# A change to a kernel

A Trainium2 kernel in Tile for eight cores. Each change is traced through the code before it is run; then its result is given, and at the end why.

## The inputs

From the reference program:

~~~python
D_MODEL = 1024
BATCH = 1
SEQ = 2048
DEPTH = 1
DIFF_HEADS = 4
DIFF_QK_DIM = 64
DIFF_V_DIM = 2 * DIFF_QK_DIM
DIFF_WIDTH = DIFF_HEADS * DIFF_V_DIM
RET_HEADS = 8
RET_QK_DIM = 64
RET_V_DIM = 64
RET_WIDTH = RET_HEADS * RET_V_DIM
MIX_WIDTH = DIFF_WIDTH + RET_WIDTH
D_FF = 4 * D_MODEL
Q_BLOCK = 128
RET_CHUNK = 128
NORM_EPS = 1e-6
IN_SIZES = (DIFF_HEADS * 2 * DIFF_QK_DIM, DIFF_HEADS * 2 * DIFF_QK_DIM, DIFF_WIDTH,
            RET_HEADS * RET_QK_DIM, RET_HEADS * RET_QK_DIM, RET_WIDTH, RET_WIDTH)
IN_WIDTH = sum(IN_SIZES)
kernel_name = 'hybrid_diffattn_retention_encoder'
_drawn_inputs = setup_float32
def setup_float32(seed: int = 0) -> dict:
    key = jax.random.key(0)
    ks = jax.random.split(key, 17)
    def nrm(k, shape, scale):
        return jax.random.normal(k, shape, jnp.float32) * scale
    base_decay = jnp.log(2.0 ** (5.0 + jnp.arange(RET_HEADS, dtype=jnp.float32)) - 1.0)
    return {
        'x': nrm(ks[0], (BATCH, SEQ, D_MODEL), 1.0),
        'norm1_g': 1.0 + nrm(ks[1], (DEPTH, D_MODEL), 0.02),
        'w_in': nrm(ks[2], (DEPTH, D_MODEL, IN_WIDTH), D_MODEL ** -0.5),
        'q_norm_g': 1.0 + nrm(ks[3], (DEPTH, DIFF_QK_DIM), 0.02),
        'k_norm_g': 1.0 + nrm(ks[4], (DEPTH, DIFF_QK_DIM), 0.02),
        'lambda_q1': nrm(ks[5], (DEPTH, DIFF_HEADS, DIFF_QK_DIM), 0.1),
        'lambda_k1': nrm(ks[6], (DEPTH, DIFF_HEADS, DIFF_QK_DIM), 0.1),
        'lambda_q2': nrm(ks[7], (DEPTH, DIFF_HEADS, DIFF_QK_DIM), 0.1),
        'lambda_k2': nrm(ks[8], (DEPTH, DIFF_HEADS, DIFF_QK_DIM), 0.1),
        'diff_out_g': 1.0 + nrm(ks[9], (DEPTH, DIFF_WIDTH), 0.02),
        'ret_decay_fwd': base_decay + nrm(ks[10], (DEPTH, RET_HEADS), 0.05),
        'ret_decay_bwd': base_decay + nrm(ks[11], (DEPTH, RET_HEADS), 0.05),
        'ret_gn_g': 1.0 + nrm(ks[12], (DEPTH, RET_WIDTH), 0.02),
        'w_out': nrm(ks[13], (DEPTH, MIX_WIDTH, D_MODEL), MIX_WIDTH ** -0.5),
        'norm2_g': 1.0 + nrm(ks[14], (DEPTH, D_MODEL), 0.02),
        'w_mlp1': nrm(ks[15], (DEPTH, D_MODEL, D_FF), D_MODEL ** -0.5),
        'w_mlp2': nrm(ks[16], (DEPTH, D_FF, D_MODEL), D_FF ** -0.5),
    }
def setup_float32(seed=0):
    import zlib
    import numpy as np
    out = dict(_drawn_inputs(seed))
    spreads = {}
    factors = {'q_norm_g': 5.002,
     'k_norm_g': 6.311,
     'diff_out_g': 5.731,
     'ret_gn_g': 7.799,
     'norm2_g': 3.509}
    for name, (base, spread) in spreads.items():
        noise = np.random.default_rng([zlib.crc32(name.encode()), seed]).standard_normal(out[name].shape)
        drawn = base * np.exp(spread * noise) if base else spread * noise
        out[name] = jnp.asarray(drawn.astype(out[name].dtype))
    for name, factor in factors.items():
        out[name] = (out[name] * factor).astype(out[name].dtype)
    return out
def setup_inputs():
    return {k: jnp.asarray(v).astype(jnp.bfloat16) for k, v in setup_float32(0).items()}
~~~

## The kernel

This version passes the check below. Parts that the changes do not touch are left out, as marked.

~~~python
import numpy as np
import concourse.bass as bass
import concourse.tile as tile
from concourse import mybir
F32 = mybir.dt.float32
F16 = mybir.dt.float16
BF = mybir.dt.bfloat16
ACT = mybir.ActivationFunctionType
# ... lines 9 to 14 stand in the diff
def _tables():
    p = np.arange(128)[:, None]
    v = np.arange(3968)[None, :]
    dist = -np.abs(p + 128 - (v - 1792)).astype(np.float16)
    core = np.zeros((8, 128, 48), np.float32)
    cross = core[:, :, :32].reshape(8, 128, 2, 2, 8)
    for c in range(8):
        for r in range(8):
            cross[c, :, 0, 0, r] = 256.0 * (c - r - 1) if r < c else 0.0
            cross[c, :, 0, 1, r] = 0.0 if r < c else -30000.0
            cross[c, :, 1, 0, r] = 256.0 * (r - c - 1) if r > c else 0.0
            cross[c, :, 1, 1, r] = 0.0 if r > c else -30000.0
    core[:, :, :32] = cross.reshape(8, 128, 32)
# ... lines 28 to 34 left out
    core[:, :, 32:40] = rows.reshape(1, 128, 8)
    core[:, :, 40:48] = 2.0 ** np.repeat(np.arange(4), 2)
    rel = (np.arange(384)[None, :] - p - 128).astype(np.float16)
    toep = np.concatenate([np.maximum(rel, 0), np.maximum(-rel, 0)], 1).astype(np.float16)
    ident = np.eye(128, dtype=np.float16)
    return dist, core.reshape(8 * 128, 48), toep, ident
def kernel(tc, ins, outs):
# ... lines 42 to 46 left out
    toep_d = nc.inline_tensor(toep_np, name="toep_tab")
    id_d = nc.inline_tensor(id_np, name="id_tab")
    x = ins["x"]
    w_in, w_out, w1d, w2d = ins["w_in"], ins["w_out"], ins["w_mlp1"], ins["w_mlp2"]
    slopes = [2.0 ** (-2 * (h + 1)) for h in range(4)]
    V_ = nc.vector
    A_ = nc.scalar
    T_ = nc.tensor
    G_ = nc.gpsimd
    E = mybir.EngineType
    from contextlib import ExitStack
# ... lines 58 to 71 stand in the diff
        A_.preload_act_table_set("natural_log_exp_and_others")
        EPSB = per.tile([128, 1], F32, name="epsb")
# ... lines 74 to 79 stand in the diff
            wt = wp.tile([128, 4096], BF, tag="w", name="w")
            (eng or nc.sync).dma_start(out=wt[:].rearrange("p (k n) -> p k n", k=src.shape[1]), in_=src)
            return wt[:].rearrange("p (k n) -> p k n", k=src.shape[1])
        def win_block(b, eng=None):
            return load_w(w_in[0].rearrange("(k p) n -> p k n", p=128)[:, :, b * 512:(b + 1) * 512], eng)
        def bcast_load(name, n, pool, eng=None):
            tl = pool.tile([128, n], BF, name=name + "_b", bufs=1)
            (eng or nc.sync).dma_start(out=tl[:], in_=ins[name][0:1, :].to_broadcast([128, n]))
            return tl
        xs = [per.tile([128, 1024], BF, name=f"x{t}") for t in range(2)]
        nc.sync.dma_start(out=xs[0][:], in_=x[0, 0:128, :])
# ... lines 91 to 97 stand in the diff
        G_.dma_start(out=core[:], in_=core_d[bass.ds(pid * 128, 128), :])
        wk = win_block(1)
        dec = pj.tile([128, 2, 8], BF, name="dec", bufs=1)
        nc.sync.dma_start(out=dec[:, 0, :], in_=ins["ret_decay_fwd"][0:1, :].to_broadcast([128, 8]))
        nc.sync.dma_start(out=dec[:, 1, :], in_=ins["ret_decay_bwd"][0:1, :].to_broadcast([128, 8]))
        toep = pj.tile([128, 768], F16, name="toep", bufs=1)
        nc.sync.dma_start(out=toep[:], in_=toep_d[:, :])
        wv = win_block(2)
        qn = bcast_load("q_norm_g", 64, pj)
        kn = bcast_load("k_norm_g", 64, pj)
        wq = win_block(0)
        wrk = win_block(4)
        wrv = win_block(5)
        def wo_block(d, eng=None):
            return load_w(w_out[0].rearrange("(k p) n -> p k n", p=128)[:, :, d * 512:(d + 1) * 512], eng)
        def w1_block(j, eng=None):
            return load_w(w1d[0].rearrange("(k p) n -> p k n", p=128)[:, :, j * 512:(j + 1) * 512], eng)
        def w2_block(j):
            return load_w(w2d[0].rearrange("(k p) n -> p k n", p=128)[:, 4 * j:4 * j + 4, :])
# ... lines 117 to 136 stand in the diff
        idb = per.tile([128, 128], BF, name="idb")
        V_.tensor_copy(idb[:], id16[:])
        lg = att.tile([128, 2, 8], F32, name="lg")
        ab = pj.tile([128, 16], F32, name="ab", bufs=1)
        decf = dec[:].rearrange("p a h -> p (a h)")
        lgf = lg[:].rearrange("p a h -> p (a h)")
        V_.scalar_tensor_tensor(ab[:], decf, -1.0, decf, OP.mult, OP.max)
        A_.activation(ab[:], ab[:], ACT.Exp, scale=-1.0)
        A_.activation(ab[:], ab[:], ACT.Ln, bias=1.0)
        V_.scalar_tensor_tensor(lgf, decf, 0.0, ab[:], OP.min, OP.subtract)
        def project_t(ps, w, t, ks=range(8)):
            for k in ks:
# ... lines 149 to 155 stand in the diff
            l1 = pj.tile([128, 8], F32, name="ql1")
            rs = pj.tile([128, 8], F32, name="qrs")
            rsqrt(rs[:], ss[:], 64, l1[:])
            nh = pj.tile([128, 8, 64], F16, name="qnh", tag="b1k", bufs=4)
            pv = ps[:, t, :].rearrange("p (g d) -> p g d", g=8)
            if gain is None:
# ... lines 162 to 173 stand in the diff
        KT = att.tile([128, 8, 1024], F16, name="KT")
        V = att.tile([128, 8, 1024], BF, name="V")
        ST = att.tile([128, 8, 512], BF, name="ST")
        cc_cm = tc.collective(replica_groups=GROUP, shared_outs=[KT[:], V[:], ST[:]], sems=3)
# ... lines 178 to 245 stand in the diff
            A_.mul(rk[:], psrk[:, t, :], 0.125)
            for d in range(2):
# ... lines 248 to 418 stand in the diff
            rsqrt(rs[:], ssqs[t][:], 128, l1[:])
            return rs
        def close_b(t, rs):
            V_.tensor_scalar(rs[:], rs[:], 0.8, None, OP.mult)
            for h in range(4):
                V_.scalar_tensor_tensor(mixs[t][:, h * 128:(h + 1) * 128], avs[t][:, h, :], rs[:, h:h + 1],
                                        gd[:, h * 128:(h + 1) * 128], OP.mult, OP.mult)
        hn2 = [None, None]
        def op_T(t):
            pt = psx([128, 8, 128], BF, "ptm")
            for k in range(8):
                T_.transpose(pt[:, k, :], mixs[t][:, k * 128:(k + 1) * 128], idb[:])
            return pt
        def op_e(t, pt, pool):
            mT = pool.tile([128, 8, 128], BF, name="mT", tag="o2k")
# ... lines 434 to 440 stand in the diff
        def op_add(t, d, pw):
            V_.tensor_tensor(x2s[t][:, d * 512:(d + 1) * 512], pw[:], xs[t][:, d * 512:(d + 1) * 512], OP.add)
        def norm2(t, pool):
            sq = pool.tile([128, 1024], BF, name="sq2", tag="o2k")
            ss = pool.tile([128, 1], F32, name="ss2")
            A_.activation(sq[:], x2s[t][:], ACT.Square, accum_out=ss[:])
            l1 = pool.tile([128, 1], F32, name="l2")
            rs = pool.tile([128, 1], F32, name="rs2")
            rsqrt(rs[:], ss[:], 1024, l1[:])
            hn = pool.tile([128, 1024], F16, name="hn2", tag="o2k")
            V_.scalar_tensor_tensor(hn[:], x2s[t][:], rs[:, 0:1], g2[:], OP.mult, OP.mult)
            hn2[t] = hn
        def norm2_T(t):
            pt = psx([128, 8, 128], F16, "pth")
# ... lines 455 to 460 stand in the diff
                for f in range(4):
                    for k in range(8):
                        T_.matmul(pu[:, i, f, :], lhsT=w1[j][:, k, f * 128:(f + 1) * 128], rhs=h2T[t][:, k, :],
                                  start=(k == 0), stop=(k == 7))
# ... lines 465 to 471 stand in the diff
        def period(u, *fill):
            fill = list(fill) + [[]] * 4
            def run(i):
                for f in fill[i]:
                    f()
            do_s = u < 8
            do_p = 2 <= u < 10
            if do_s:
                t, h = divmod(u, 4)
                off = 128 - 128 * t
                st_ = {}
                U[u] = st_
                negm = at.tile([128, 2, 2], F32, name="negm")
                Z = at.tile([128, 2], F32, name="Z", bufs=4)
                ss = [at.tile([128, 2048], F32, name=f"ss{c}", bufs=1) for c in range(2)]
                st_["Z"] = Z
                pp = [[pss_([128, 2, 512], F32, "pp"), None], [None, None]]
                pp[1][0] = pss_([128, 2, 512], F32, "pp")
                pp[0][1] = pss_([128, 2, 512], F32, "pp")
                def smm(c, half, j):
                    r = half * 4 + 2 * j
                    sl = slice(64 * c, 64 * c + 64)
                    T_.matmul(pp[c][half][:, j, :], lhsT=qT[sl, h, t * 128:(t + 1) * 128],
                              rhs=KT[sl, r:r + 2, h * 256:(h + 1) * 256], start=True, stop=True)
                def ttr(c, half):
                    V_.tensor_tensor_reduce(
                        ss[c][:, half * 1024:(half + 1) * 1024], pp[c][half][:].rearrange("p a b -> p (a b)"),
                        dist[:, off + half * 1024:off + (half + 1) * 1024], -slopes[h],
                        3.0e38 if half == 0 else negm[:, c, 0:1], OP.add, OP.min, negm[:, c, half:half + 1])
                def expo(c):
                    e = at.tile([128, 2048], F16, name="e", bufs=3)
                    A_.activation(e[:], ss[c][:], ACT.Exp, bias=negm[:, c, 1:2], scale=-1.0, accum_out=Z[:, c:c + 1])
                    et = at.tile([128, 16, 128], F16, name="et", bufs=3)
                    nc.sync.dma_start_transpose(et[:], e[:])
                    st_[f"et{c}"] = et
                for j in range(2):
                    for c in range(2):
                        smm(c, 0, j)
                for j in range(2):
                    smm(0, 1, j)
            if do_p:
                v = u - 2
                tv, hv = divmod(v, 4)
                pst_ = U[v]
# ... lines 516 to 522 stand in the diff
                                  rhs=V[:, kt // 2, (kt % 2) * 512 + hv * 128:(kt % 2) * 512 + (hv + 1) * 128],
                                  start=(kt == 0), stop=(kt == 15))
            if do_s:
                ttr(0, 0)
                ttr(0, 1)
            run(0)
            if do_p:
                pv(0)
            if do_s:
                pp[1][1] = pss_([128, 2, 512], F32, "pp")
# ... lines 533 to 537 left out
            if do_p:
                pv(1)
                t1 = at.tile([128, 128], F32, name="t1")
                A_.activation(t1[:], po[:, 0, :], ACT.Copy, scale=rz[:, 0:1])
# ... lines 542 to 545 left out
            if do_p:
                av = avs[tv]
                V_.scalar_tensor_tensor(av[:, hv, :], po[:, 1, :], rz[:, 1:2], t1[:], OP.mult, OP.add)
                junk = at.tile([128, 128], BF, name="junk")
                A_.activation(junk[:], av[:, hv, :], ACT.Square, accum_out=ssqs[tv][:, hv:hv + 1])
            run(3)
        hold = {}
        def go(f, *args, key=None):
            def g():
                r = f(*[hold[a] if isinstance(a, str) else a for a in args])
                if key:
                    hold[key] = r
# ... lines 558 to 609 stand in the diff
        ogs = [fin.tile([128, 8, n], BF, name=f"og{i}", bufs=1) for i, (_, _, n) in enumerate(pieces)]
        with tc.collective(replica_groups=GROUP, shared_outs=[o[:] for o in ogs], sems=len(pieces)) as c2:
# ... lines 612 to 618 stand in the diff
                                                     repeat="R p f -> S p R f")
                c2.wait_inc(c2.sems[i], inc, acquire=[ogs[i][:]])
                nc.sync.dma_start(out=outv[t][:, :, c0:c0 + n], in_=ogs[i][:])
~~~

## The check

Each version is built for the chip and then run in the instruction-level simulator with its race detector on. The run must end, and the outputs must be finite and agree with the reference within bounds. A version can fail by a data race, a semaphore race, a deadlock, NaN or inf, wrong values, a read of memory that it has not written, or a refusal by the build. The simulator fills memory that was never written with NaN and refuses most reads of bytes that still belong to an earlier tile. Tile gives a tile its slot at its first write; tiles of one tag take their slots in the order in which the code first writes them, while other ready work may be reordered; a deadlock over slots is found when the kernel is built. The race detector takes semaphore waits and drains, with what follows from them, as order. Queue order serves between TensorE's matmuls and transposes, except in the row-tile case below; on another engine it does not order a compute instruction's write after an earlier compute instruction's read, whatever the distance. It also counts as data races, when nothing orders them, two engines on one PSUM bank and 32-partition quadrant, reads included; two matmuls from different row tiles of one tiling mode into one bank and quadrant; and two Pool instructions in which different Q7 cores both read or both write the same 16 partitions, the cores being counted from each operand's start partition. A wait on an engine's compute instruction covers its earlier compute instructions. Most reads of SBUF or PSUM bytes last written under another tensor's name are refused, padding included.

## Change 1, to the kernel above

~~~diff
--- before.py
+++ after.py
@@ -9,6 +9,7 @@
 OP = mybir.AluOpType
 AX = mybir.AxisListType
 EPS = 1e-6
+NW = 4
 GROUP = [list(range(8))]
 def input_shard_spec():
     return {"x": (None, ("core_a", "core_b", "hbm"), None)}
@@ -58,14 +59,16 @@
     es = ExitStack()
     with es:
         per = es.enter_context(tc.tile_pool(name="per", bufs=1))
-        wp = es.enter_context(tc.tile_pool(name="wp", bufs=8, reuse_waits="tile"))
+        wp = es.enter_context(tc.tile_pool(name="wp", bufs=NW, reuse_waits="tile"))
         psS = es.enter_context(tc.tile_pool(name="psS", bufs=3, space=bass.MemoryType.PSUM))
-        psX = es.enter_context(tc.tile_pool(name="psX", bufs=2, space=bass.MemoryType.PSUM))
+        psX = es.enter_context(tc.tile_pool(name="psX", bufs=1, space=bass.MemoryType.PSUM))
         x2s = [per.tile([128, 1024], F32, name="x2_0"), None]
         h2T = [per.tile([128, 8, 128], F16, name="h2T0"), None]
-        u2T = [per.tile([128, 32, 128], BF, name="u2T0"), None]
+        u2a = per.tile([128, 8, 128], BF, name="u2a")
         att_cm = tc.tile_pool(name="att", bufs=1)
         att = att_cm.__enter__()
+        pm_cm = tc.tile_pool(name="pm", bufs=1)
+        pm = pm_cm.__enter__()
         pj_cm = tc.tile_pool(name="pj", bufs=2)
         pj = pj_cm.__enter__()
         es.enter_context(tc.manual_schedule(engines={E.PE, E.Activation, E.DVE, E.Pool, E.SP}))
@@ -74,6 +77,8 @@
         V_.memset(EPSB[:], EPS)
         def psx(shape, dt, name):
             return psX.tile(shape, dt, tag="x", name=name)
+        def psy(shape, dt, name):
+            return psX.tile(shape, dt, tag="y", name=name)
         def pss_(shape, dt, name):
             return psS.tile(shape, dt, tag="S", name=name)
         def load_w(src, eng=None):
@@ -91,7 +96,7 @@
         nc.sync.dma_start(out=xs[1][:], in_=x[0, 128:256, :])
         id16 = per.tile([128, 128], F16, name="id16")
         nc.sync.dma_start(out=id16[:], in_=id_d[:, :])
-        g1 = pj.tile([128, 1024], BF, name="g1", bufs=1)
+        g1 = pj.tile([128, 1024], BF, name="g1", tag="b2k", bufs=6)
         nc.sync.dma_start(out=g1[:], in_=ins["norm1_g"][0:1, :].to_broadcast([128, 1024]))
         pid = G_.partition_id()
         core = att.tile([128, 48], F32, name="core")
@@ -117,20 +122,20 @@
         def rsqrt(dst, src, n, tmp):
             A_.activation(tmp, src, ACT.Ln, scale=1.0 / n, bias=EPSB[:, 0:1])
             A_.activation(dst, tmp, ACT.Exp, scale=-0.5)
-        hT = pj.tile([128, 8, 256], F16, name="hT", bufs=1)
+        hT = pm.tile([128, 8, 256], F16, name="hT")
         ss1 = pj.tile([128, 2], F32, name="ss1", bufs=1)
         l1 = pj.tile([128, 2], F32, name="l1", bufs=1)
         rs1 = pj.tile([128, 2], F32, name="rs1", bufs=1)
-        sqa = pj.tile([128, 1024], BF, name="sqa", tag="b2k")
-        sqb = pj.tile([128, 1024], BF, name="sqb", tag="b2k")
+        sqa = pj.tile([128, 1024], BF, name="sqa", tag="b2k", bufs=6)
+        sqb = pj.tile([128, 1024], BF, name="sqb", tag="b2k", bufs=6)
         A_.activation(sqa[:], xs[0][:], ACT.Square, accum_out=ss1[:, 0:1])
         V_.tensor_tensor_reduce(sqb[:], xs[1][:], xs[1][:], 1.0, 0.0, OP.mult, OP.add, ss1[:, 1:2])
         rsqrt(rs1[:, 0:1], ss1[:, 0:1], 1024, l1[:, 0:1])
         rsqrt(rs1[:, 1:2], ss1[:, 1:2], 1024, l1[:, 1:2])
         for t in range(2):
-            hn = pj.tile([128, 1024], F16, name="hn")
+            hn = pj.tile([128, 1024], F16, name="hn", tag="b2k", bufs=6)
             V_.scalar_tensor_tensor(hn[:], xs[t][:], rs1[:, t:t + 1], g1[:], OP.mult, OP.mult)
-            pt = psx([128, 8, 128], F16, "pt")
+            pt = (psx, psy)[t]([128, 8, 128], F16, "pt")
             for k in range(8):
                 T_.transpose(pt[:, k, :], hn[:, k * 128:(k + 1) * 128], id16[:])
             A_.copy(hT[:, :, t * 128:(t + 1) * 128], pt[:])
@@ -149,7 +154,7 @@
                 T_.matmul(ps[:, t, :], lhsT=hT[:, k, t * 128:(t + 1) * 128], rhs=w[:, k, :],
                           start=(k == 0), stop=(k == 7))
         def qk_norm(ps, t, gain):
-            sq = pj.tile([128, 512], F32, name="qsq", tag="b2k")
+            sq = pj.tile([128, 512], F32, name="qsq", tag="b2k", bufs=6)
             A_.activation(sq[:], ps[:, t, :], ACT.Square)
             ss = pj.tile([128, 8], F32, name="qss")
             V_.tensor_reduce(ss[:], sq[:].rearrange("p (g d) -> p g d", g=8), AX.X, OP.add)
@@ -162,12 +167,12 @@
                 V_.tensor_tensor(rs[:], rs[:], core[:, 40:48], OP.mult)
                 V_.tensor_tensor(nh[:], pv, rs[:].unsqueeze(2).to_broadcast([128, 8, 64]), OP.mult)
             else:
-                nn = pj.tile([128, 8, 64], F32, name="qnn", tag="b2k")
+                nn = pj.tile([128, 8, 64], F32, name="qnn", tag="b2k", bufs=6)
                 V_.tensor_tensor(nn[:], pv, rs[:].unsqueeze(2).to_broadcast([128, 8, 64]), OP.mult)
                 V_.tensor_tensor(nh[:], nn[:], gain, OP.mult)
             return nh[:].rearrange("p g d -> p (g d)")
         def heads_T(src, dst, t, dt, ident):
-            pt = psx([128, 4, 128], dt, "ptr")
+            pt = (psx, psy)[t]([128, 4, 128], dt, "ptr")
             for pr in range(4):
                 T_.transpose(pt[:, pr, :], src[:, pr * 128:(pr + 1) * 128], ident[:])
             A_.copy(dst[:, :, t * 128:(t + 1) * 128], pt[:])
@@ -178,68 +183,80 @@
         cc = cc_cm.__enter__()
         def bcast(i, dst, src):
             return cc.remote_dma_broadcast_einops(dst, src, remote_sem=cc.sems[i], repeat="R p f -> S p R f")
-        D = pj.tile([128, 8, 384], BF, name="D", bufs=1)
-        def decay_table(h):
-            d1 = pj.tile([128, 384], F32, name="d1", bufs=1)
-            V_.tensor_scalar(d1[:], toep[:, 0:384], lg[:, 0, h:h + 1], None, OP.mult)
-            d2 = pj.tile([128, 384], F32, name="d2")
-            V_.scalar_tensor_tensor(d2[:], toep[:, 384:768], lg[:, 1, h:h + 1], d1[:], OP.mult, OP.add)
-            A_.activation(D[:, h, :], d2[:], ACT.Exp)
+        D = pm.tile([128, 8, 384], BF, name="D")
+        dts = {}
+        def decay_a(h):
+            d1 = pj.tile([128, 384], F32, name="d1")
+            d2 = pj.tile([128, 384], F32, name="d2", bufs=1)
+            G_.tensor_tensor(d1[:], toep[:, 0:384], lg[:, 0, h:h + 1].to_broadcast([128, 384]), OP.mult)
+            G_.tensor_tensor(d2[:], toep[:, 384:768], lg[:, 1, h:h + 1].to_broadcast([128, 384]), OP.mult)
+            G_.tensor_tensor(d1[:], d1[:], d2[:], OP.add)
+            dts[h] = d1
+        def decay_b(h):
+            A_.activation(D[:, h, :], dts[h][:], ACT.Exp)
+        rowsw = att.tile([128, 4, 2, 8], F32, name="rowsw")
+        rv5 = rowsw[:].rearrange("p (k d) t h -> p k d t h", d=2)
+        rows5 = core[:, 32:40].rearrange("p (k d t) -> p k d t", d=2, t=2)
+        for d in range(2):
+            for k in range(2):
+                G_.tensor_tensor(rv5[:, k, d], lg[:, d:d + 1, :].to_broadcast([128, 2, 8]),
+                                 rows5[:, k, d, :].unsqueeze(2).to_broadcast([128, 2, 8]), OP.mult)
+        A_.activation(rowsw[:], rowsw[:], ACT.Exp)
+        decay_a(0)
+        decay_a(1)
         kT = pj.tile([128, 4, 256], F16, name="kT", bufs=1)
         v_l = pj.tile([128, 2, 512], BF, name="v_l", bufs=1)
         psk = pss_([128, 2, 512], F32, "psk")
         project_t(psk, wk, 0)
         project_t(psk, wk, 1)
-        for h in range(3):
-            decay_table(h)
         nk0 = qk_norm(psk, 0, None)
         nk1 = qk_norm(psk, 1, None)
         psv = pss_([128, 2, 512], F32, "psv")
         project_t(psv, wv, 0)
+        project_t(psv, wv, 1, range(4))
         heads_T(nk0, kT, 0, F16, id16)
-        project_t(psv, wv, 1, range(4))
+        project_t(psv, wv, 1, range(4, 8))
         heads_T(nk1, kT, 1, F16, id16)
         inc_k = bcast(0, KT[:], kT[:].rearrange("p h s -> p (h s)"))
-        project_t(psv, wv, 1, range(4, 8))
         qgk = pj.tile([128, 64], F32, name="qgk", bufs=1)
         V_.tensor_tensor(qgk[:], qn[:], kn[:], OP.mult)
         qg8 = pj.tile([128, 8, 64], F32, name="qg8", bufs=1)
         for h in range(4):
             V_.tensor_scalar(qg8[:, 2 * h:2 * h + 2, :], qgk[:].unsqueeze(1).to_broadcast([128, 2, 64]),
                              0.5 * 2.0 ** h, None, OP.mult)
-        rowsw = att.tile([128, 4, 2, 8], F32, name="rowsw")
-        for kind in range(4):
-            for t in range(2):
-                V_.tensor_scalar(rowsw[:, kind, t, :], lg[:, kind % 2, :],
-                                 core[:, 32 + kind * 2 + t:33 + kind * 2 + t], None, OP.mult)
         A_.copy(v_l[:], psv[:])
-        wrq = win_block(3, A_)
-        wrg = win_block(6, A_)
-        A_.activation(rowsw[:], rowsw[:], ACT.Exp)
         inc_v = bcast(1, V[:], v_l[:].rearrange("p t n -> p (t n)"))
         dist = att.tile([128, 2176], F16, name="dist")
         G_.dma_start(out=dist[:], in_=dist_d[:, bass.ds(pid * (-256) + 1792, 2176)])
+        decay_b(0)
+        decay_b(1)
         qT = att.tile([128, 4, 256], F16, name="qT")
-        rkT = pj.tile([128, 4, 256], BF, name="rkT", bufs=1)
+        rkT = pm.tile([128, 4, 256], BF, name="rkT")
         kw = pj.tile([128, 2, 2, 8, 64], BF, name="kw", bufs=1)
-        rv = pj.tile([128, 2, 512], BF, name="rv", bufs=1)
+        rv = pm.tile([128, 2, 512], BF, name="rv")
         st = pj.tile([128, 2, 4, 64], BF, name="st", bufs=1)
-        rqT = att.tile([128, 4, 256], BF, name="rqT")
+        rqT = [att.tile([128, 4, 256], BF, name=f"rqT{i}") for i in range(3)]
+        gr = pm.tile([128, 512], BF, name="gr_b")
         psq = pss_([128, 2, 512], F32, "psq")
         project_t(psq, wq, 0)
         project_t(psq, wq, 1)
-        decay_table(3)
         nq0 = qk_norm(psq, 0, qg8[:])
         nq1 = qk_norm(psq, 1, qg8[:])
-        psrk = pss_([128, 2, 512], F32, "psrk")
-        project_t(psrk, wrk, 0)
-        project_t(psrk, wrk, 1)
-        heads_T(nq0, qT, 0, F16, id16)
+        wrq = win_block(3, A_)
         lamv = pj.tile([128, 4, 256], BF, name="lamv", bufs=1)
         for i, n in enumerate(["lambda_q1", "lambda_k1", "lambda_q2", "lambda_k2"]):
             A_.dma_start(
                 out=lamv[:, i, :], in_=ins[n][0:1].rearrange("o h d -> o (h d)").to_broadcast([128, 256]))
-        gr = bcast_load("ret_gn_g", 512, pj, A_)
+        A_.dma_start(out=gr[:], in_=ins["ret_gn_g"][0:1, :].to_broadcast([128, 512]))
+        for h in range(2, 8):
+            decay_a(h)
+            decay_b(h)
+        psrk = pss_([128, 2, 512], F32, "psrk")
+        project_t(psrk, wrk, 0)
+        project_t(psrk, wrk, 1, range(4))
+        heads_T(nq0, qT, 0, F16, id16)
+        project_t(psrk, wrk, 1, range(4, 8))
+        heads_T(nq1, qT, 1, F16, id16)
         rks = []
         for t in range(2):
             rk = pj.tile([128, 512], BF, name="rk", tag="b1k", bufs=4)
@@ -248,171 +265,152 @@
                 V_.tensor_tensor(kw[:, d, t], rk[:].rearrange("p (h e) -> p h e", h=8),
                                  rowsw[:, d, t, :].unsqueeze(2).to_broadcast([128, 8, 64]), OP.mult)
             rks.append(rk)
+        ctc = core[:, 0:32].rearrange("p (d a r) -> p d a r", d=2, a=2)
+        cw = att.tile([128, 2, 8, 4], F32, name="cw")
+        for d in range(2):
+            for hh in range(2):
+                sl = slice(64 * hh, 64 * hh + 64)
+                lgv = lg[sl, d, :].rearrange("p (a b) -> p b a", b=2)[:, hh:hh + 1, :]
+                G_.tensor_tensor(cw[sl, d], ctc[sl, d, 0, :].unsqueeze(2).to_broadcast([64, 8, 4]),
+                                 lgv.to_broadcast([64, 8, 4]), OP.mult)
+                G_.tensor_tensor(cw[sl, d], cw[sl, d], ctc[sl, d, 1, :].unsqueeze(2).to_broadcast([64, 8, 4]), OP.add)
         psrv = pss_([128, 2, 512], F32, "psrv")
         project_t(psrv, wrv, 0)
-        heads_T(nq1, qT, 1, F16, id16)
+        heads_T(rks[0], rkT, 0, BF, idb)
+        A_.copy(rv[:, 0, :], psrv[:, 0, :])
         project_t(psrv, wrv, 1)
-        heads_T(rks[0], rkT, 0, BF, idb)
-        A_.copy(rv[:], psrv[:])
-        psrq = pss_([128, 2, 512], F32, "psrq")
-        project_t(psrq, wrq, 0)
         heads_T(rks[1], rkT, 1, BF, idb)
-        gd = bcast_load("diff_out_g", 512, per, A_)
-        g2 = bcast_load("norm2_g", 1024, per, A_)
-        rqs = []
-        def rq_copy(t):
-            rq = pj.tile([128, 512], BF, name="rq", tag="b1k", bufs=4)
-            A_.copy(rq[:], psrq[:, t, :])
-            rqs.append(rq)
+        A_.copy(rv[:, 1, :], psrv[:, 1, :])
+        lp = pj.tile([128, 2, 256], F32, name="lp", tag="b2k", bufs=6)
+        V_.tensor_tensor(lp[:, 0, :], lamv[:, 0, :], lamv[:, 1, :], OP.mult)
+        V_.tensor_tensor(lp[:, 1, :], lamv[:, 2, :], lamv[:, 3, :], OP.mult)
+        ls = pj.tile([128, 8], F32, name="ls", bufs=1)
+        V_.tensor_reduce(ls[:], lp[:].rearrange("p a (h d) -> p (a h) d", h=4), AX.X, OP.add)
         for d in range(2):
-            pst = psx([128, 4, 128], F32, "pst")
+            pst = (psx, psy)[d]([128, 4, 128], F32, "pst")
             for pr in range(4):
                 for t in range(2):
                     T_.matmul(pst[:, pr, :], lhsT=kw[:, d, t, 2 * pr:2 * pr + 2, :].rearrange("p a e -> p (a e)"),
                               rhs=rv[:, t, pr * 128:(pr + 1) * 128], start=(t == 0), stop=(t == 1))
-            V_.tensor_copy(st[0:64, d], pst[0:64, :, 0:64])
+            A_.copy(st[0:64, d], pst[0:64, :, 0:64])
             V_.tensor_copy(st[64:128, d], pst[64:128, :, 64:128])
         inc_s = bcast(2, ST[:], st[:].rearrange("p d r e -> p (d r e)"))
-        rq_copy(0)
-        project_t(psrq, wrq, 1)
-        heads_T(rqs[0], rqT, 0, BF, idb)
-        rq_copy(1)
-        for h in range(4, 8):
-            decay_table(h)
-        wo = [wo_block(d, A_) for d in range(2)]
-        psrg = pss_([128, 2, 512], F32, "psrg")
-        project_t(psrg, wrg, 0)
-        heads_T(rqs[1], rqT, 1, BF, idb)
-        ctc = core[:, 0:32].rearrange("p (d a r) -> p d a r", d=2, a=2)
-        cw = att.tile([128, 2, 8, 4], F32, name="cw")
-        for d in range(2):
-            for hh in range(2):
-                for pr in range(4):
-                    sl = slice(64 * hh, 64 * hh + 64)
-                    V_.scalar_tensor_tensor(cw[sl, d, :, pr], ctc[sl, d, 0, :],
-                                            lg[sl, d, 2 * pr + hh:2 * pr + hh + 1],
-                                            ctc[sl, d, 1, :], OP.mult, OP.add)
         A_.activation(cw[:], cw[:], ACT.Exp)
-        lp = pj.tile([128, 2, 256], F32, name="lp", tag="b2k")
-        V_.tensor_tensor(lp[:, 0, :], lamv[:, 0, :], lamv[:, 1, :], OP.mult)
-        V_.tensor_tensor(lp[:, 1, :], lamv[:, 2, :], lamv[:, 3, :], OP.mult)
-        ls = pj.tile([128, 8], F32, name="ls", bufs=1)
-        V_.tensor_reduce(ls[:], lp[:].rearrange("p a (h d) -> p (a h) d", h=4), AX.X, OP.add)
         le = pj.tile([128, 8], F32, name="le", bufs=1)
         A_.activation(le[:], ls[:], ACT.Exp)
         nlam = att.tile([128, 4], F32, name="nlam")
         V_.scalar_tensor_tensor(nlam[:], le[:, 4:8], -0.2, le[:, 0:4], OP.add, OP.subtract)
-        sil = att.tile([128, 2, 512], BF, name="sil")
-        ys = [att.tile([128, 8, 64], F32, name=f"y{t}") for t in range(2)]
-        pys = [psx([128, 8, 64], F32, "py") for t in range(2)]
-        Pts = {}
-        def intra_s(pr):
-            Pt = pj.tile([128, 2, 2, 256], BF, name="Pt")
-            Pts[pr] = Pt
-            for jt in range(2):
-                ps = pss_([128, 2, 512], F32, "pssr")
-                for hh in range(2):
-                    sl = slice(64 * hh, 64 * hh + 64)
-                    T_.matmul(ps[:, hh, 0:256], lhsT=rkT[sl, pr, jt * 128:(jt + 1) * 128], rhs=rqT[sl, pr, :],
-                              start=True, stop=True)
-                V_.tensor_tensor(Pt[:, :, jt, :], ps[:, :, 0:256],
-                                 D[:, 2 * pr:2 * pr + 2, (1 - jt) * 128:(1 - jt) * 128 + 256], OP.mult)
-        def intra_y(pr):
-            Pt = Pts[pr]
-            for t in range(2):
-                for hh in range(2):
-                    h = 2 * pr + hh
-                    for jt in range(2):
-                        T_.matmul(pys[t][:, h, :], lhsT=Pt[:, hh, jt, t * 128:(t + 1) * 128],
-                                  rhs=rv[:, jt, h * 64:(h + 1) * 64], start=(jt == 0), stop=(jt == 1))
-        rgs, cls = [], []
-        def gate_a(t):
-            rgc = pj.tile([128, 512], F32, name="rgc", tag="rgc")
-            A_.copy(rgc[:], psrg[:, t, :])
-            cl = pj.tile([128, 512], F32, name="cl", tag="cl")
-            V_.tensor_scalar(cl[:], psrg[:, t, :], -80.0, None, OP.max)
-            G_.tensor_tensor(rgc[:], rgc[:], gr[:], OP.mult)
-            rgs.append(rgc)
-            cls.append(cl)
-        def gate_b(t):
-            cl = cls[t]
-            A_.activation(cl[:], cl[:], ACT.Exp, scale=-1.0)
-            A_.activation(cl[:], cl[:], ACT.Ln, bias=1.0)
-            A_.activation(cl[:], cl[:], ACT.Exp, scale=-1.0)
-        def gate_c(t):
-            V_.tensor_tensor(sil[:, t, :], cls[t][:], rgs[t][:], OP.mult)
-        intra_s(0)
-        gate_a(0)
-        project_t(psrg, wrg, 1)
-        intra_y(0)
-        intra_s(1)
-        gate_b(0)
-        gate_a(1)
-        intra_y(1)
-        intra_s(2)
-        gate_c(0)
-        gate_b(1)
-        intra_y(2)
-        intra_s(3)
-        gate_c(1)
-        intra_y(3)
-        for t in range(2):
-            A_.copy(ys[t][:], pys[t][:])
         cc.wait_inc(cc.sems[0], inc_k, acquire=[KT[:]])
         cc.wait_inc(cc.sems[1], inc_v, acquire=[V[:]])
         cc.wait_inc(cc.sems[2], inc_s, acquire=[ST[:]])
         cc_cm.__exit__(None, None, None)
         pj_cm.__exit__(None, None, None)
-        w1 = [w1_block(j) for j in range(2)]
+        sil = att.tile([128, 2, 512], BF, name="sil")
+        ys = att.tile([128, 2, 8, 64], F32, name="ys")
+        wrg = win_block(6, A_)
+        gd = per.tile([128, 512], BF, name="gd_b")
+        g2 = per.tile([128, 1024], BF, name="g2_b")
+        wo = []
+        w1 = []
         at_cm = tc.tile_pool(name="at", bufs=2, reuse_waits="tile")
         at = at_cm.__enter__()
         mixs = [per.tile([128, 1024], BF, name=f"mix{t}") for t in range(2)]
         Pst = att.tile([128, 2, 4, 64], BF, name="Pst")
-        def states():
+        rq = [pm.tile([128, 512], BF, name=f"rq{t}") for t in range(2)]
+        rqw = [[pm.tile([128, 512], BF, name=f"rqw{d}{t}") for t in range(2)] for d in range(2)]
+        rgc = [pm.tile([128, 512], F32, name=f"rgc{t}") for t in range(2)]
+        cl = [pm.tile([128, 512], F32, name=f"cl{t}") for t in range(2)]
+        def proj_half(ps, w, t, half):
+            for k in range(4 * half, 4 * half + 4):
+                T_.matmul(ps[:], lhsT=hT[:, k, t * 128:(t + 1) * 128], rhs=w[:, k, :], start=(k == 0), stop=(k == 7))
+            return ps
+        def rq_e(t, ps):
+            A_.copy(rq[t][:], ps[:])
             for d in range(2):
-                for pr in range(4):
-                    tm = at.tile([128, 8, 64], F32, name="tm", bufs=1)
-                    G_.tensor_tensor(tm[:], ST[:, :, d * 256 + pr * 64:d * 256 + (pr + 1) * 64],
-                                     cw[:, d, :, pr].unsqueeze(2).to_broadcast([128, 8, 64]), OP.mult)
-                    G_.tensor_tensor(tm[:, 0:4], tm[:, 0:4], tm[:, 4:8], OP.add)
-                    G_.tensor_tensor(tm[:, 0:2], tm[:, 0:2], tm[:, 2:4], OP.add)
-                    G_.tensor_tensor(Pst[:, d, pr], tm[:, 0], tm[:, 1], OP.add)
-        def cross_a(t, d):
-            pc = [psx([128, 4, 64], F32, "pc") for _ in range(2)]
+                G_.tensor_tensor(rqw[d][t][:].rearrange("p (h e) -> p h e", h=8), rq[t][:].rearrange("p (h e) -> p h e", h=8),
+                                 rowsw[:, 2 + d, t, :].unsqueeze(2).to_broadcast([128, 8, 64]), OP.mult)
+        def rq_T(i, tag):
+            src = rq if i == 0 else rqw[i - 1]
+            pt = tag([128, 4, 256], BF, "prq")
             for pr in range(4):
+                for t in range(2):
+                    T_.transpose(pt[:, pr, t * 128:(t + 1) * 128], src[t][:, pr * 128:(pr + 1) * 128], idb[:])
+            return pt
+        def rq_c(i, pt):
+            A_.copy(rqT[i][:], pt[:])
+        def rg_e(t, ps):
+            A_.copy(rgc[t][:], ps[:])
+            G_.tensor_scalar(cl[t][:], rgc[t][:], -80.0, None, OP.max)
+            G_.tensor_tensor(rgc[t][:], rgc[t][:], gr[:], OP.mult)
+        def gate_b(t):
+            A_.activation(cl[t][:], cl[t][:], ACT.Exp, scale=-1.0)
+            A_.activation(cl[t][:], cl[t][:], ACT.Ln, bias=1.0)
+        def gate_c(t):
+            A_.activation(cl[t][:], cl[t][:], ACT.Exp, scale=-1.0)
+            G_.tensor_tensor(sil[:, t, :], cl[t][:], rgc[t][:], OP.mult)
+        tms = {}
+        def states_a(d):
+            tm = at.tile([128, 8, 4, 64], BF, name="tm", bufs=1)
+            G_.tensor_tensor(tm[:], ST[:, :, d * 256:(d + 1) * 256].rearrange("p r (a e) -> p r a e", a=4),
+                             cw[:, d].unsqueeze(3).to_broadcast([128, 8, 4, 64]), OP.mult)
+            tms[d] = tm
+        def states_s(d):
+            ps = psx([128, 256], F32, "pss")
+            for r in range(8):
+                T_.matmul(ps[:], lhsT=idb[:], rhs=tms[d][:, r].rearrange("p a e -> p (a e)"), start=(r == 0), stop=(r == 7))
+            return ps
+        def states_c(d, ps):
+            A_.copy(Pst[:, d].rearrange("p a e -> p (a e)"), ps[:])
+        Pts = {}
+        def intra_s(pr, hh):
+            sl = slice(64 * hh, 64 * hh + 64)
+            ps = psx([128, 2, 256], F32, "pss")
+            for jt in range(2):
+                T_.matmul(ps[:, jt, :], lhsT=rkT[sl, pr, jt * 128:(jt + 1) * 128], rhs=rqT[0][sl, pr, :],
+                          start=True, stop=True)
+            return ps
+        def intra_d(pr, hh, ps):
+            Pt = pm.tile([128, 2, 256], BF, name="Pt", bufs=4)
+            Pts[pr, hh] = Pt
+            for jt in range(2):
+                V_.tensor_tensor(Pt[:, jt, :], ps[:, jt, :],
+                                 D[:, 2 * pr + hh, (1 - jt) * 128:(1 - jt) * 128 + 256], OP.mult)
+        def intra_y(pr):
+            ps = psx([128, 2, 2, 64], F32, "psy")
+            for t in range(2):
+                tsl = slice(t * 128, (t + 1) * 128)
                 for hh in range(2):
+                    h = 2 * pr + hh
                     sl = slice(64 * hh, 64 * hh + 64)
-                    T_.matmul(pc[hh][:, pr, :], lhsT=rqT[sl, pr, t * 128:(t + 1) * 128],
-                              rhs=Pst[sl, d, pr, :], start=True, stop=True)
-            return pc
-        def cross_b(t, d, pc):
-            y = ys[t]
-            for hh in range(2):
-                yw = at.tile([128, 4, 64], F32, name="yw")
-                wv_ = rowsw[:, 2 + d, t, :].rearrange("p (a b) -> p a b", b=2)[:, :, hh:hh + 1]
-                V_.tensor_tensor(yw[:], pc[hh][:], wv_.to_broadcast([128, 4, 64]), OP.mult)
-                yv = y[:].rearrange("p (a b) e -> p a b e", b=2)[:, :, hh, :]
-                G_.tensor_tensor(yv, yv, yw[:], OP.add)
+                    for jt in range(2):
+                        T_.matmul(ps[:, t, hh, :], lhsT=Pts[pr, hh][:, jt, tsl],
+                                  rhs=rv[:, jt, h * 64:(h + 1) * 64], start=(jt == 0), stop=False)
+                    for d in range(2):
+                        T_.matmul(ps[:, t, hh, :], lhsT=rqT[1 + d][sl, pr, tsl], rhs=Pst[sl, d, pr, :],
+                                  start=False, stop=(d == 1))
+            return ps
+        def y_c(pr, ps):
+            A_.copy(ys[:, :, 2 * pr:2 * pr + 2, :], ps[:])
         def gn_a(t):
-            y = ys[t]
+            y = ys[:, t]
             mu = at.tile([128, 8], F32, name="mu")
-            V_.tensor_reduce(mu[:], y[:], AX.X, OP.add)
+            V_.tensor_reduce(mu[:], y, AX.X, OP.add)
             V_.tensor_scalar(mu[:], mu[:], -1.0 / 64, None, OP.mult)
-            G_.tensor_tensor(y[:], y[:], mu[:].unsqueeze(2).to_broadcast([128, 8, 64]), OP.add)
+            G_.tensor_tensor(y, y, mu[:].unsqueeze(2).to_broadcast([128, 8, 64]), OP.add)
             sq = at.tile([128, 8, 64], F32, name="ysq", bufs=1)
-            G_.tensor_tensor(sq[:], y[:], y[:], OP.mult)
+            G_.tensor_tensor(sq[:], y, y, OP.mult)
             return sq
         def gn_b(t, sq):
             vs = at.tile([128, 8], F32, name="vs")
             V_.tensor_reduce(vs[:], sq[:], AX.X, OP.add)
             return vs
         def gn_c(t, vs):
-            y = ys[t]
+            y = ys[:, t]
             l1 = at.tile([128, 8], F32, name="vl1")
             rs = at.tile([128, 8], F32, name="vrs")
             rsqrt(rs[:], vs[:], 64, l1[:])
-            G_.tensor_tensor(y[:], y[:], rs[:].unsqueeze(2).to_broadcast([128, 8, 64]), OP.mult)
-            G_.tensor_tensor(mixs[t][:, 512:1024], y[:].rearrange("p h e -> p (h e)"), sil[:, t, :], OP.mult)
+            G_.tensor_tensor(y, y, rs[:].unsqueeze(2).to_broadcast([128, 8, 64]), OP.mult)
+            G_.tensor_tensor(mixs[t][:, 512:1024], y.rearrange("p h e -> p (h e)"), sil[:, t, :], OP.mult)
         def close_a(t):
             l1 = at.tile([128, 4], F32, name="al1")
             rs = at.tile([128, 4], F32, name="ars")
@@ -434,7 +432,7 @@
             A_.copy(mT[:], pt[:])
             return mT
         def op_mm(t, mT, d):
-            pw = psx([128, 512], F32, "pw")
+            pw = (psx, psy)[d]([128, 512], F32, "pw")
             for k in range(8):
                 T_.matmul(pw[:], lhsT=mT[:, k, :], rhs=wo[d][:, k, :], start=(k == 0), stop=(k == 7))
             return pw
@@ -455,6 +453,11 @@
             for k in range(8):
                 T_.transpose(pt[:, k, :], hn2[t][:, k * 128:(k + 1) * 128], id16[:])
             A_.copy(h2T[t][:], pt[:])
+        u2T = [None, None]
+        def u2(t, k, n):
+            if t == 0 and k < 8:
+                return u2a[:, k:k + n, :]
+            return u2T[t][:, k - 8 * (t == 0):k - 8 * (t == 0) + n, :]
         def mlp1(t, pool, js, eng):
             pu = pss_([128, 2, 4, 128], F32, "pu")
             for i, j in enumerate(js):
@@ -465,7 +468,7 @@
             for i, j in enumerate(js):
                 r = pool.tile([128, 4, 128], F32, name="r")
                 A_.activation(r[:], pu[:, i], ACT.Relu)
-                eng.tensor_tensor(u2T[t][:, 4 * j:4 * j + 4, :], r[:], r[:], OP.mult)
+                eng.tensor_tensor(u2(t, 4 * j, 4), r[:], r[:], OP.mult)
         avs = [at.tile([128, 4, 128], F32, name="av") for _ in range(2)]
         ssqs = [at.tile([128, 4], F32, name="ssq") for _ in range(2)]
         U = {}
@@ -516,7 +519,7 @@
                 rz = at.tile([128, 2], F32, name="rz")
                 V_.reciprocal(rz[:], pst_["Z"][:])
                 V_.tensor_tensor(rz[:, 1:2], rz[:, 1:2], nlam[:, hv:hv + 1], OP.mult)
-                po = psx([128, 2, 128], F32, "po")
+                po = psy([128, 2, 128], F32, "po")
                 def pv(c):
                     for kt in range(16):
                         T_.matmul(po[:, c, :], lhsT=pst_[f"et{c}"][:, kt, :],
@@ -558,52 +561,71 @@
             return g
         def load1(j):
             return lambda: w1.append(w1_block(j))
-        states()
-        period(0, [], [], [], [load1(2)])
-        period(1, [], [], [], [load1(3)])
-        period(2, [], [], [], [load1(4)])
-        period(3, [], [], [], [load1(5), go(cross_a, 0, 0, key="p")])
-        period(4, [go(cross_b, 0, 0, "p")], [], [go(cross_a, 0, 1, key="p")], [go(cross_b, 0, 1, "p")])
-        period(5, [], [go(gn_a, 0, key="s0")], [], [go(cross_a, 1, 0, key="p")])
-        period(6, [go(cross_b, 1, 0, "p"), go(close_a, 0, key="rs"), go(gn_b, 0, "s0", key="v0")],
-               [go(gn_c, 0, "v0")], [go(close_b, 0, "rs"), go(cross_a, 1, 1, key="p")], [go(cross_b, 1, 1, "p")])
-        period(7, [go(op_T, 0, key="pt")], [go(op_e, 0, "pt", at, key="m")],
-               [go(op_mm, 0, "m", 0, key="w"), go(gn_a, 1, key="s1")],
-               [go(op_add, 0, 0, "w"), go(op_mm, 0, "m", 1, key="w")])
-        period(8, [go(op_add, 0, 1, "w"), go(gn_b, 1, "s1", key="v1"), go(norm2, 0, at)],
-               [go(gn_c, 1, "v1")], [], [go(norm2_T, 0), go(mlp1, 0, at, [0, 1], G_)])
-        period(9, [], [], [], [go(close_a, 1, key="rs"), go(close_b, 1, "rs"), go(mlp1, 0, at, [2, 3], G_)])
+        def half(w, t, tag, key):
+            return go(lambda: proj_half(tag([128, 512], F32, "pp1"), w(), t, 0), key=key)
+        def half2(w, t, key):
+            return go(lambda ps: proj_half(ps, w(), t, 1), key)
+        def wo_load(d):
+            return lambda: wo.append(wo_block(d))
+        def small():
+            nc.sync.dma_start(out=gd[:], in_=ins["diff_out_g"][0:1, :].to_broadcast([128, 512]))
+            nc.sync.dma_start(out=g2[:], in_=ins["norm2_g"][0:1, :].to_broadcast([128, 1024]))
+        WQ, WG = (lambda: wrq), (lambda: wrg)
+        def isd(pr, hh):
+            return go(intra_d, pr, hh, "is")
+        def iss(pr, hh):
+            return go(intra_s, pr, hh, key="is")
+        period(0, [half(WQ, 0, psx, "a")], [half2(WQ, 0, "a"), half(WQ, 1, psy, "b")],
+               [go(rq_e, 0, "a")], [half2(WQ, 1, "b"), wo_load(0)])
+        period(1, [go(rq_e, 1, "b"), half(WG, 0, psx, "a")], [half2(WG, 0, "a"), go(rq_T, 0, psy, key="b")],
+               [go(rg_e, 0, "a"), go(rq_c, 0, "b")], [half(WG, 1, psx, "a"), wo_load(1), lambda: states_a(0)])
+        period(2, [half2(WG, 1, "a"), go(gate_b, 0)], [go(rg_e, 1, "a"), iss(0, 0)],
+               [isd(0, 0), iss(0, 1), go(gate_c, 0)], [isd(0, 1), go(rq_T, 1, psx, key="a"), small])
+        period(3, [go(rq_c, 1, "a"), go(states_s, 0, key="p")], [go(states_c, 0, "p"), lambda: states_a(1), go(rq_T, 2, psx, key="a")],
+               [go(rq_c, 2, "a"), iss(1, 0), go(gate_b, 1)], [isd(1, 0), iss(1, 1), load1(0), go(gate_c, 1)])
+        period(4, [isd(1, 1), go(states_s, 1, key="p")], [go(states_c, 1, "p")],
+               [go(intra_y, 0, key="y")], [go(y_c, 0, "y"), go(intra_y, 1, key="y")])
+        period(5, [go(y_c, 1, "y"), iss(2, 0)], [isd(2, 0), iss(2, 1)], [isd(2, 1), iss(3, 0), load1(1)],
+               [isd(3, 0), iss(3, 1)])
+        period(6, [isd(3, 1), go(intra_y, 2, key="y"), go(close_a, 0, key="rs")], [go(y_c, 2, "y"), go(intra_y, 3, key="y")],
+               [go(y_c, 3, "y"), go(close_b, 0, "rs")], [go(gn_a, 0, key="s0")])
+        period(7, [go(gn_a, 1, key="s1")], [go(gn_b, 0, "s0", key="v0")], [go(gn_c, 0, "v0"), go(gn_b, 1, "s1", key="v1")],
+               [go(gn_c, 1, "v1")])
+        period(8, [go(op_T, 0, key="pt"), go(op_e, 0, "pt", at, key="m")], [],
+               [], [go(op_mm, 0, "m", 0, key="w"), go(op_mm, 0, "m", 1, key="w1"), go(op_add, 0, 0, "w"), go(op_add, 0, 1, "w1"), go(norm2, 0, at)])
+        period(9, [], [], [], [go(close_a, 1, key="rs"), go(close_b, 1, "rs"),
+                               go(norm2_T, 0), go(mlp1, 0, at, [0, 1], G_)])
         at_cm.__exit__(None, None, None)
+        pm_cm.__exit__(None, None, None)
         att_cm.__exit__(None, None, None)
+        wp2 = es.enter_context(tc.tile_pool(name="wp2", bufs=10, reuse_waits="tile"))
         fin = es.enter_context(tc.tile_pool(name="fin", bufs=2, reuse_waits="tile"))
-        wp2 = es.enter_context(tc.tile_pool(name="wp2", bufs=5, reuse_waits="tile"))
         x2s[1] = fin.tile([128, 1024], F32, name="x2_1", bufs=1)
         h2T[1] = fin.tile([128, 8, 128], F16, name="h2T1", bufs=1)
+        u2T[0] = fin.tile([128, 24, 128], BF, name="u2T0", bufs=1)
         u2T[1] = fin.tile([128, 32, 128], BF, name="u2T1", bufs=1)
-        def w2_block2(j):
+        def late(src):
             wt = wp2.tile([128, 4096], BF, tag="w", name="wb")
-            v = wt[:].rearrange("p (k n) -> p k n", k=4)
-            nc.sync.dma_start(out=v, in_=w2d[0].rearrange("(k p) n -> p k n", p=128)[:, 4 * j:4 * j + 4, :])
+            v = wt[:].rearrange("p (k n) -> p k n", k=src.shape[1])
+            nc.sync.dma_start(out=v, in_=src)
             return v
-        w2 = [None] * 8
+        for j in range(2, 8):
+            w1.append(late(w1d[0].rearrange("(k p) n -> p k n", p=128)[:, :, j * 512:(j + 1) * 512]))
+        w2 = [late(w2d[0].rearrange("(k p) n -> p k n", p=128)[:, 4 * j:4 * j + 4, :]) for j in range(4)]
         pt = op_T(1)
         mT = op_e(1, pt, fin)
-        mlp1(0, fin, [4], G_)
+        mlp1(0, fin, [2], G_)
         pws = [op_mm(1, mT, d) for d in range(2)]
         for d in range(2):
             op_add(1, d, pws[d])
-        w1.append(w1_block(6))
-        w1.append(w1_block(7))
-        for j in range(5):
-            w2[j] = w2_block2(j)
         norm2(1, fin)
-        mlp1(0, fin, [5], G_)
+        for j in range(3, 6):
+            mlp1(0, fin, [j], G_)
         norm2_T(1)
         mlp1(0, fin, [6, 7], G_)
         for j in range(0, 8, 2):
             mlp1(1, fin, [j, j + 1], V_)
-        for j in range(5, 8):
-            w2[j] = w2_block(j)
+        w2 += [w2_block(j) for j in range(4, 8)]
         outv = out[0].rearrange("(r t p) n -> t p r n", r=8, t=2)
         ots = [fin.tile([128, 1024], BF, name=f"ot{t}", bufs=1) for t in range(2)]
         pieces = [(0, 0, 512), (0, 512, 512), (1, 0, 512), (1, 512, 256), (1, 768, 256)]
@@ -612,7 +634,7 @@
             for i, (t, c0, n) in enumerate(pieces):
                 po = pss_([128, 512], F32, "pm")
                 for k in range(32):
-                    T_.matmul(po[:, 0:n], lhsT=u2T[t][:, k, :], rhs=w2[k // 4][:, k % 4, c0:c0 + n],
+                    T_.matmul(po[:, 0:n], lhsT=u2(t, k, 1)[:, 0, :], rhs=w2[k // 4][:, k % 4, c0:c0 + n],
                               start=(k == 0), stop=(k == 31))
                 V_.tensor_tensor(ots[t][:, c0:c0 + n], po[:, 0:n], x2s[t][:, c0:c0 + n], OP.add)
                 inc = c2.remote_dma_broadcast_einops(ogs[i][:], ots[t][:, c0:c0 + n], remote_sem=c2.sems[i],
~~~

### Trace

1. Hunks in order.
- Pools: `NW = 4`, `wp` 8→4 slots, `psX` bufs 1 with tags "x" and "y", new pool `pm`, `u2a` in place of `u2T0`.
- Front: `g1`, `sqa`, `sqb`, `hn`, `qsq`, `qnn`, `lp` share tag `b2k`, bufs 6. `hT`, `D`, `rkT`, `rv`, `gr` move to `pm`.
- Decay tables, `rowsw` and `cw` move to Pool, with half-partition slices for `cw`.
- Projections of rq and rg, gating, `states_*`, `intra_*` and `y_c` move into the periods, on one-bank tiles.
- Cross term: `rqw` scaled before transposing, accumulated in `intra_y`.
- Tail: `wp2` with 10 slots before `fin`, `u2()` indexing, later `w2_block(4..7)`.

2. PSUM count. `psS` takes 3 × 4096 B = 6 banks. "x" and "y" take one each, total 8. The largest new one-bank tile is `prq`, [128,4,256] BF = 2048 B, exactly one bank.

3. Do four `wp` slots deadlock? Order: wk s0, wv s1, wq s2, wrk s3, wrv s0, wrq s1, wrg s2, wo0 s3, wo1 s0, w1[0] s1, w1[1] s2, then w2[4..7] in s3, s0, s1, s2. wrv waits on SP for the k projection, whose x, `g1`, id and wk loads all precede it on SP. wrq waits for `project_t(psv...)`, already issued on PE before. w1[0] (period 3) needs wrq finished, which is period 0 `half2(WQ, 1, "b")`. w1[1] (period 5) needs wrg finished, period 2 `half2(WG, 1, "a")`. w2[4] needs wo0 finished, the `op_mm(1, mT, d)` above it. No wait points forward into a cycle.

4. SBUF is near the limit, so in bytes, small tiles rounded to 32.
- per: 4096+2048+2048+32+4096+256+256+1024+2048+4096 = 20000.
- wp: 32768.
- att: 192+64+16384+16384+8192+256+4352+2048+6144+256+32+2048+4096+1024 = 61472.
- pm: 4096+6144+2048+2048+1024+2048+4096+4096+4096+4096 = 33792.
- at: ss 16384, e 12288, et 12288, tm 4096, ysq 2048, o2k 4096, r 4096, av 4096, t1 1024, junk 512, small tiles 896 = 61824.
Sum 209856 against about 208 KiB, the usable size in the Trainium skill's SBUF page. It fits with about 3,000 B spare. The `pj` phase is smaller than `at` (12288 for `b2k`, about 25 KB for the rest). In the tail, 20000+32768+81920 plus about 65.7 KB in `fin` also fits.

5. Tags "x" and "y", traced. Period 0: "a" opens in x and closes with `rq_e(0)`; "b" opens in y and closes with `rq_e(1)` in period 1 run 0. Period 1: WG "a" in x, `rq_T(0, psy)` in y, read by `rq_c(0)` before period 2's `po` takes y. Period 3: `rq_c(1)`, `states_s(0)`, `states_c(0)`, `rq_T(2)`, `rq_c(2)`, `iss(1,0)` alternate writer and reader. Period 8 run 3: `op_mm` d=1 takes y after `av` has read `po`, and `op_add(0, 1, "w1")` frees it before period 9. Each reader precedes the next writer.

6. Single slots elsewhere. `tm`: `states_a(0)` in period 1, read by `states_s(0)` in period 3 run 0, rewritten in run 1. `ysq` bufs=1 looks worse: `gn_a(1)` is in period 7 run 0, while `gn_b(0)`, which frees the slot, is in run 1. Does this close a cycle? Pool waits there for VectorE's `gn_b(0)`. VectorE reaches it through `mu` of t=1, the ttr work and `rz`; none needs Pool work after the blocked write, and `gn_b(1)` comes only in run 2. Pool stalls, then proceeds. `Pt` bufs=4: tile (2,0) reuses (0,0) after `intra_y(0)` in period 4.

7. Pool operands. `cw[sl, d]` at 64:128 runs on cores 0–3, while `decay_a(7)` used cores 4–7 there. Is that ordered? The hh=0 add reads the hh=0 product just written, so it carries a wait on that multiply, covering earlier Pool work; the hh=1 instructions come after it. The last `cw` add is followed by `rqw` over 128 partitions, which waits for `A_.copy(rq[t][:], ps[:])`, queued after `A_.activation(cw[:], cw[:], ACT.Exp)`, which waits for that add. Ordered. No new Pool operand is in PSUM: `rg_e` copies to `rgc` first.

8. Row tiles in `intra_y`. For hh=0, `rqT[1 + d][sl, pr, tsl]` uses rows 0–63; for hh=1 rows 64–127, into one bank and the same output partitions. Does this count as two row tiles of one mode meeting? Between (hh=0, d=1) and (hh=1, d=0) stand two K=128 matmuls, `lhsT=Pts[pr, hh][:, jt, tsl]`, into that same region. These use every row and a different tiling mode, so queue order serves on both sides and the order follows through them. The same holds from t=0, hh=1 to t=1, hh=0. It is the least certain point. In `intra_s` each tile has a single row tile, and the VectorE read separates tiles.

9. Accumulation flags. Each group of four has one `start=True`, on jt=0, and finishes before the next begins; the Trainium skill's PSUM page says a later `first_mm` clears bits, not data. `proj_half` splits a group by other banks' work only, since x and y belong to one tile at a time.

10. Values. `rowsw[kind]` = lg[kind%2] × rows via (k d). `cw` uses lg at h = 2·pr+hh, as before. Scaling rq rows by `rowsw[:, 2 + d, t, :]` equals the former scaling of output rows. `states_s` sums eight bf16 products in fp32 by identity. `d1`: slot 0 is rewritten by `decay_a(2)` after `decay_b(0)`.

11. Names and first writers. After `pj` closes, reads go to `hT`, `D`, `rkT`, `rv`, `gr` (pm) and att tiles, all written earlier. `gd` and `g2` are loaded by `small` in period 2, first read in periods 6 and 8. `Pst` has both d by period 4 run 1, before `intra_y(0)` in run 2. `u2(0, 4, 4)` lands in `u2a[4:8]`; `u2(0, 8, 4)` in `u2T[0][0:4]`, created before `mlp1(0, fin, [2], G_)`. Late loads: 6 + 4 fill the 10 slots exactly.

12. Weighing. No certain fault was met. The riskiest new access is the cross matmul of `intra_y` in alternating row halves of one bank, closed by the full-row matmuls between; second is the spare SBUF of about 3,000 B. A pass is forecast, with a race as the main alternative.

Verdict before the run: it passes the check (chance of passing: 69 in 100).

### Result

The version failed with a data race.

~~~text
concourse.bass_interp.WorkerRaceCondition: Worker process crashed during simulation: 1 (exit code 1), 2 (exit code 1), 3 (exit code 1), 5 (exit code 1), 6 (exit code 1), 7 (exit code 1)
Worker 1 raised bass_rust.PsumBankConflict: PSUM bank conflict (core 0): PE WRITE(psy_936) and the earlier PE WRITE(psy_936) both use PSUM bank 6, partitions 0-31, and nothing orders them: the earlier instruction is PE instruction #712 and engine PE is only synchronized with PE instructions through #636. PSUM collision: two Tensor Engine matmuls from different row tiles (stationary operands at SBUF partitions 0 and 64, tiling mode 64x128) write the same PSUM bank quadrant (partitions 0-127 and 0-127) without ordering. The PE array runs different row tiles of one tiling mode concurrently; on tr [cut]
Prior Instruction I-940 :  PE Matmult out=[dt.float32@psy_936_set:[[256, 128], [1, 64]]] in=[dt.bfloat16@Pst_524_set+256:[[512, 64], [1, 64]], dt.bfloat16@rqT2_312_set:[[1024, 64], [1, 128]]] start_tensor_calc=False stop_tensor_calc=True tile_size=(64, 128) tile_position=(0, 0) ldweights=False  layer=timed_kernel
Current Instruction I-943 :  PE Matmult out=[dt.float32@psy_936_set+64:[[256, 128], [1, 64]]] in=[dt.bfloat16@Pst_524_set+32768:[[512, 64], [1, 64]], dt.bfloat16@rqT1_311_set+65536:[[1024, 64], [1, 128]]] start_tensor_calc=False stop_tensor_calc=False tile_size=(64, 128) tile_position=(64, 0) ldweights=False  layer=timed_kernel
Prior Instruction Traceback:
File "kernel.py", line 586, in kernel
period(4, [isd(1, 1), go(states_s, 1, key="p")], [go(states_c, 1, "p")],
File "kernel.py", line 545, in period
run(2)
File "kernel.py", line 479, in run
f()
File "kernel.py", line 558, in g
r = f(*[hold[a] if isinstance(a,
~~~

## Trying a fix

Step 8 weighed this pair and wrongly held it ordered. The message names two writes of `psy_936`, PSUM bank 6, in tiling mode 64x128. The prior I-940, PE instruction #712, is hh=0, d=1: `rqT2`, row tile (0, 0). The current I-943 is hh=1, d=0: `rqT1`, row tile (64, 0). The two K=128 matmuls between them give no order, and PE is synchronized only through #636. The change set this off by accumulating both heads' `rqT[1 + d][sl, ...]` products in one tile; the old `cross_a` had one tile per head. Splitting the tile lacks a bank, since "y" holds `po`. A repair must keep every matmul of `intra_y` on one row tile: contract all 128 rows against a `Pst` zero outside its head's rows. `intra_s` and `smm` use one row tile per PSUM tile.

~~~diff
--- before.py
+++ after.py
@@ -316,5 +316,6 @@
         at = at_cm.__enter__()
         mixs = [per.tile([128, 1024], BF, name=f"mix{t}") for t in range(2)]
-        Pst = att.tile([128, 2, 4, 64], BF, name="Pst")
+        Pst = att.tile([128, 2, 4, 128], BF, name="Pst")
+        V_.memset(Pst[:], 0.0)
         rq = [pm.tile([128, 512], BF, name=f"rq{t}") for t in range(2)]
         rqw = [[pm.tile([128, 512], BF, name=f"rqw{d}{t}") for t in range(2)] for d in range(2)]
@@ -361,5 +362,7 @@
             return ps
         def states_c(d, ps):
-            A_.copy(Pst[:, d].rearrange("p a e -> p (a e)"), ps[:])
+            for hh in range(2):
+                sl = slice(64 * hh, 64 * hh + 64)
+                A_.copy(Pst[sl, d, :, sl], ps[sl, :].rearrange("p (a e) -> p a e", a=4))
         Pts = {}
         def intra_s(pr, hh):
@@ -387,5 +390,5 @@
                                   rhs=rv[:, jt, h * 64:(h + 1) * 64], start=(jt == 0), stop=False)
                     for d in range(2):
-                        T_.matmul(ps[:, t, hh, :], lhsT=rqT[1 + d][sl, pr, tsl], rhs=Pst[sl, d, pr, :],
+                        T_.matmul(ps[:, t, hh, :], lhsT=rqT[1 + d][:, pr, tsl], rhs=Pst[:, d, pr, sl],
                                   start=False, stop=(d == 1))
             return ps
~~~

Every matmul of `intra_y` now contracts 128 rows, so no two row tiles meet in its bank; queue order serves. The other head's rows meet zeros and leave the sums unchanged. The memset precedes both copies, and Tile orders them. `Pst` grows by 1024 B, which leaves about 2,000 B by step 4's count. The main risk is a second fault after period 4, in the later periods or the tail, that this one hid. Chance of passing: 75 in 100.

The patched version passed the check.

The run confirms the patch, which was not run on a chip. It cures the fault, giving up 1024 B and contracting zero rows. "the old `cross_a` had one tile per head" is false: one per row half, four heads each. "A repair must" is false: separate tiles would also do. "'y' holds `po`" fails for `intra_y(2)`, issued before `pv(0)`, and `intra_y(1)`, issued after the `av` read. No other printed place needs mending.

## Why change 1 failed

Queue order does not serve across row tiles of one tiling mode that write one PSUM bank and quadrant: the check's text says so, and the Trainium skill's PSUM page leaves that synchronization to software. Before the change, a separate `pc` tile for each row half protected these products. The skill page reports, measured, error 1004 for such writes at four or more fp32 columns; here there are 64, but whether the full-row matmuls between would prevent it on a chip was not tested.

The trace in hindsight. Step 8 found the exact pair and then closed it: "These use every row and a different tiling mode, so queue order serves on both sides and the order follows through them." That chaining was assumed; between row tiles of one mode the check takes order only from semaphore waits and drains, with what follows from them. The next sentence of step 8, on t=0, hh=1 to t=1, hh=0, rests on the same assumption, and step 12 repeated the error.

Step 4 gives its tail figure, "about 65.7 KB in `fin`", without addends; a recount of the printed tiles comes to 65728 bytes, so it holds. Its `at` total adds up too: 61824, with the small tiles entered as a lump of 896. The patched version adds 1024 bytes to `att` and still built.

Step 9's reading of the flags holds: each region's group of four ran to its end before the next `start=True`. It had no bearing on the row-tile conflict.

To carry over. When a change makes matmuls from different row tiles of one tiling mode, such as partition slices 0:64 and 64:128, write one PSUM bank and quadrant, look for a semaphore wait or a drain that orders them, or else keep them in separate banks or quadrants or on one row tile, as the patch does; full-row matmuls queued between them did not order them here.
